# A change to a kernel

A Trainium2 kernel in Tile. Each change is traced through the code before it is run; then its result is given, and at the end why.

## The inputs

From the reference program:

~~~python
D_MODEL = 2048
BATCH = 1
SEQ = 256
DEPTH = 1
EPS = 1e-6
GLA_HEADS = 8
GLA_DV = D_MODEL // 2 // GLA_HEADS
GLA_DK = GLA_DV // 2
GLA_GATE_RANK = 16
GLA_GATE_NORMALIZER = 16.0
GLA_CHUNK = 64
MOBA_HEADS = 8
MOBA_HEAD_DIM = D_MODEL // 2 // MOBA_HEADS
MOBA_BLOCK = 256
MOBA_TOPK = 3
MOBA_QCHUNK = 32
ROPE_THETA = 500000.0
ROPE_DIMS = MOBA_HEAD_DIM // 4
PEER_HEADS = 8
PEER_N_KEYS = 128
PEER_N_EXPERTS = PEER_N_KEYS * PEER_N_KEYS
PEER_QUERY_DIM = 256
PEER_TOPK = 16
PEER_TOKEN_CHUNK = 128
IN_SPLITS = (GLA_HEADS * GLA_DK, GLA_HEADS * GLA_DK, GLA_HEADS * GLA_DV, GLA_HEADS * GLA_DV, GLA_GATE_RANK,
             MOBA_HEADS * MOBA_HEAD_DIM, MOBA_HEADS * MOBA_HEAD_DIM, MOBA_HEADS * MOBA_HEAD_DIM)
IN_WIDTH = sum(IN_SPLITS)
MIX_WIDTH = GLA_HEADS * GLA_DV + MOBA_HEADS * MOBA_HEAD_DIM
kernel_name = "hybrid_gla_moba_peer_adaln"
_drawn_inputs = setup_inputs
def setup_inputs(seed: int = 0) -> dict:
    key = jax.random.key(seed)
    ks = jax.random.split(key, 16)
    D = D_MODEL
    nrm = lambda k, shape, s: jax.random.normal(k, shape, jnp.float32) * s
    return {
        "x": nrm(ks[0], (BATCH, SEQ, D), 1.0),
        "c": nrm(ks[1], (BATCH, D), 1.0),
        "positions": jnp.broadcast_to(jnp.arange(SEQ, dtype=jnp.int32)[None, :], (BATCH, SEQ)),
        "w_ada": nrm(ks[2], (D, 6 * D), 0.5 * D ** -0.5),
        "b_ada": nrm(ks[3], (6 * D,), 0.01),
        "norm1_g": 1.0 + nrm(ks[4], (D,), 0.02),
        "w_in": nrm(ks[5], (D, IN_WIDTH), D ** -0.5),
        "gla_w_a2": nrm(ks[6], (GLA_GATE_RANK, GLA_HEADS * GLA_DK), GLA_GATE_RANK ** -0.5),
        "gla_b_a": nrm(ks[7], (GLA_HEADS * GLA_DK,), 0.1),
        "gla_norm_g": 1.0 + nrm(ks[8], (GLA_DV,), 0.02),
        "moba_q_norm_g": 1.0 + nrm(ks[9], (MOBA_HEAD_DIM,), 0.02),
        "moba_k_norm_g": 1.0 + nrm(ks[10], (MOBA_HEAD_DIM,), 0.02),
        "w_out": nrm(ks[11], (MIX_WIDTH, D), MIX_WIDTH ** -0.5),
        "norm2_g": 1.0 + nrm(ks[12], (D,), 0.02),
        "peer_w_q": nrm(ks[13], (D, PEER_HEADS * PEER_QUERY_DIM), D ** -0.5),
        "peer_sub_keys": nrm(ks[14], (PEER_HEADS, 2, PEER_N_KEYS, PEER_QUERY_DIM // 2), (PEER_QUERY_DIM // 2) ** -0.5),
        "peer_u": nrm(jax.random.fold_in(ks[15], 0), (PEER_N_EXPERTS, D), D ** -0.5),
        "peer_v": nrm(jax.random.fold_in(ks[15], 1), (PEER_N_EXPERTS, D), 1.0),
    }
def setup_inputs(seed=0):
    import zlib
    import numpy as np
    out = dict(_drawn_inputs(seed))
    spreads = {}
    factors = {'norm1_g': 3.979,
     'gla_b_a': 3.576,
     'gla_norm_g': 16.518,
     'moba_q_norm_g': 23.573,
     'moba_k_norm_g': 8.0,
     'norm2_g': 8.0}
    for name, (base, spread) in spreads.items():
        noise = np.random.default_rng([zlib.crc32(name.encode()), seed]).standard_normal(out[name].shape)
        drawn = base * np.exp(spread * noise) if base else spread * noise
        out[name] = __import__('jax').numpy.asarray(drawn.astype(out[name].dtype))
    for name, factor in factors.items():
        out[name] = (out[name] * factor).astype(out[name].dtype)
    return out
~~~

## The kernel

This version passes the check below. Parts that the changes do not touch are left out, as marked.

~~~python
import math
from contextlib import ExitStack
import numpy as np
import concourse.bass as bass
import concourse.tile as tile
from concourse import mybir
from concourse._compat import with_exitstack
F32 = mybir.dt.float32
F32R = mybir.dt.float32r
F16 = mybir.dt.float16
I32 = mybir.dt.int32
U32 = mybir.dt.uint32
AF = mybir.ActivationFunctionType
OP = mybir.AluOpType
# ... lines 15 to 17 left out
T = 256
KB = D // 128
EPS = 1e-6
NJ = 128
GROUPS = ((0, 16), (16, 24), (40, 24))
DENSE = 64
HEAD = 4
AHEAD = 22
EARLY = 8
ATLAST = 3
ROOM = 8
IDLE = 1
START = 2
SPLITS = 3
LOADS = 7
EARLYX = 4
WFIRST = 5
WMORE = 2
ON_V = (121,)
ANGLES = 12
SMALL = 2
# ... lines 39 to 46 stand in the diff
LAG = 2
SLOPE = 20
MORE = 42
GATE_SCALE = 4096.0
NEG = -3.0e38
MASKED = -1.0e30
def _pieces(value, bits, n):
    out, rest = [], value
    for _ in range(n - 1):
        e = math.floor(math.log2(abs(rest)))
        step = 2.0 ** (e - bits + 1)
        p = math.trunc(rest / step) * step
        out.append(p)
        rest -= p
    out.append(float(np.float32(rest)))
    return out
@with_exitstack
def hybrid_layer(ctx, tc, x, xt, c, pos, w_ada0, w_ada, w_gate, b_cols, n1g, w_in, w_ga, wa2, ba, gla_g, q_g, k_g,
                 w_out, n2g, w_q, keys, u, v, out, dbg=None):
    nc = tc.nc
    V, S, G, P = nc.vector, nc.scalar, nc.gpsimd, nc.tensor
# ... lines 68 to 74 left out
    def const(shape, dtype, name):
        return consts.tile(shape, dtype, name=name)
    ccol = const([128, KB], F32, "ccol")
    jp = const([128, 128], F32, "jp")
    G.iota(jp, pattern=[[1, 128]], base=0, channel_multiplier=-1, allow_small_or_imprecise_dtypes=True)
    ident = const([128, 128], F32, "ident")
    V.tensor_scalar(ident, jp, 0.0, None, op0=OP.is_equal)
# ... lines 82 to 84 left out
    G.iota(io2, pattern=[[1, 128], [0, 2]], base=0, channel_multiplier=0, allow_small_or_imprecise_dtypes=True)
    io16 = const([128, 16], F32, "io16")
    G.iota(io16, pattern=[[1, 16]], base=0, channel_multiplier=0, allow_small_or_imprecise_dtypes=True)
# ... lines 88 to 93 left out
    posi = const([128, 2], I32, "posi")
# ... lines 95 to 98 left out
        raw = pool.tile([128, width], F32, name="raw")
# ... lines 100 to 104 left out
    def rstd_of(pool, ss, n, width, tag):
        r = pool.tile([128, n], F32, name=tag, tag=tag)
        G.tensor_scalar(r, ss, 1.0 / width, EPS, op0=OP.mult, op1=OP.add)
        G.tensor_tensor(r, r, nhalf[:, :n], op=OP.pow)
        return r
    clock = {"PE": 0.0}
    def pe(out, lhs, rhs, **kw):
        clock["PE"] += rhs.free_size() / 1000 * (0.422 if rhs.dtype == F32R else 0.836)
        P.matmul(out, lhs, rhs, **kw)
    def mm3(ps, lh, ll, rh, rl, start, stop):
        pe(ps, lh, rh, start=start, stop=False)
        pe(ps, lh, rl, start=False, stop=False)
        pe(ps, ll, rh, start=False, stop=stop)
    sc = const([128, KB], F32, "sc")
    def ada_step(ch, b, acc, raw):
        for k in range(2):
# ... lines 121 to 124 left out
            else:
                V.scalar_tensor_tensor(acc, w, sc[:, kb:kb + 1], acc, op0=OP.mult, op1=OP.add)
# ... lines 127 to 129 left out
    def mod_of(m, n, acc, ps):
        for k in range(n):
            pe(ps[:, k:k + 1], acc[:, 128 * k:128 * (k + 1)], ones[:, 0:1], start=True, stop=True)
        V.tensor_tensor(mod[:, m:m + n], ps[:, 0:n], bcol[:, m:m + n], op=OP.add)
    def split_hi(r, pool=None, tag="hl"):
        t = (pool or hlp).tile([128, 2, 1024], F32R, name="hl", tag=tag)
        S.activation(t[:, 0], r, AF.Copy)
        return t
    def split_lo(r, t, eng):
        eng.tensor_tensor(t[:, 1], r, t[:, 0].bitcast(F32), op=OP.subtract)
# ... lines 140 to 142 left out
    def shifted(k0, n, zT, which):
        full = w4([128, n, T], "full")
        for k in range(n):
            V.tensor_scalar(full[:, k], zT[:, k], acol[:, which, k0 + k:k0 + k + 1],
                            mod[:, 48 * which + k0 + k:48 * which + k0 + k + 1], op0=OP.mult, op1=OP.add)
        return full
    def hi_of(full, t=None, k0=0, n=4):
        if t is None:
            t = hTp.tile([128, 2, 4, T], F32R, name="hT")
        S.activation(t[:, 0, k0:k0 + n], full, AF.Copy)
        return t
    def lo_of(full, t, k0=0, n=4):
        V.tensor_tensor(t[:, 1, k0:k0 + n], full, t[:, 0, k0:k0 + n].bitcast(F32), op=OP.subtract)
        return t
    def a_cols(which, k0, n=4):
        V.scalar_tensor_tensor(acol[:, which, k0:k0 + n], mod[:, 48 * which + 16 + k0:48 * which + 16 + k0 + n],
                               1.0, ncol[:, which, k0:k0 + n], op0=OP.add, op1=OP.mult)
# ... lines 160 to 163 left out
    adap = front.enter_context(tc.tile_pool(name="adap", bufs=3))
    c1 = front.enter_context(tc.tile_pool(name="c1", bufs=1))
    wk = front.enter_context(tc.tile_pool(name="wk", bufs=2))
    psA = front.enter_context(tc.tile_pool(name="psA", bufs=2, space=PSUM))
    def w4(shape, name, dtype=F32):
        return wk.tile(shape, dtype, name=name, tag="w4", bufs=3)
    def w2(shape, name, dtype=F32):
        return wk.tile(shape, dtype, name=name, tag="w2", bufs=3)
    def mm_ps(name="mm"):
        return psA.tile([128, 512], F32, name=name, tag="mm", bufs=3)
    def tp_ps(name="tp"):
        return psA.tile([128, 512], F32, name=name, tag="tp", bufs=2)
    def at_ps(name="at"):
        return psA.tile([128, 512], F32, name=name, tag="at", bufs=2)
    def big(name, slot):
        return pj.tile([128, 2048], F32, name=name, tag=f"pj{slot}")
    EN = mybir.EngineType
    ordered = ExitStack()
    ordered.enter_context(tc.manual_schedule(engines={EN.PE, EN.DVE, EN.Activation, EN.Pool}))
    def pair_of(name):
# ... lines 184 to 189 stand in the diff
    coming, due, ada = [], [], {"loaded": 0, "done": 0, "step": 0}
    def ada_load():
        if ada["loaded"] < len(columns):
            g, b = columns[ada["loaded"]]
            m, n = groups[g]
            coming.append((load((w_ada0[g, b] if n == 2 else w_ada[m // 4, b]), adap, 1024), m, n, b))
            ada["loaded"] += 1
    def ada_op():
        if not coming:
            return
        raw, m, n, b = coming.pop(0)
        w, nk = 128 * n, 8 // n
        if b == 0:
            ada["acc"] = psA.tile([128, 512], F32, name="acc", tag="acc", bufs=1)
        acc = ada["acc"][:, 0:w]
        for k in range(nk):
            kb = nk * b + k
# ... lines 207 to 209 left out
            elif kb < KB - 1:
                V.scalar_tensor_tensor(acc, part, sc[:, kb:kb + 1], acc, op0=OP.mult, op1=OP.add)
            else:
                total = adap.tile([128, 512], F32, name="total", bufs=2)
                V.scalar_tensor_tensor(total[:, 0:w], part, sc[:, kb:kb + 1], acc, op0=OP.mult, op1=OP.add)
                due.append((m, n, total, ada["done"], ada["step"]))
        ada["done"] += 1
        ada_load()
    def ada_ends(when=lambda done, step: True):
        while due and when(*due[0][3:]):
            m, n, total = due.pop(0)[:3]
            mod_of(m, n, total, tp_ps("ada_ps"))
    def ada_until(n):
        while ada["done"] < n:
# ... lines 224 to 226 left out
        ada_ends(lambda done, step: done < n)
# ... lines 228 to 234 left out
    raws, parts = [], []
    def w_load():
        if len(raws) < len(weights_in):
            kind, *at_ = weights_in[len(raws)][:4]
            raws.append(load(w_in[at_[1], at_[0], at_[2]] if kind == "in" else w_out[at_[0], at_[1]], rawp, 1024))
    def w_split(eng=G):
        if len(parts) < len(weights_in):
            parts.append(split(raws[len(parts)], eng))
# ... lines 243 to 251 left out
    cmask = c1.tile([128, 128], F32, name="cmask")
    V.tensor_scalar(cmask, jp, 0.0, MASKED, op0=OP.is_gt, op1=OP.mult)
    low = c1.tile([128, 128], F32, name="low")
    V.tensor_scalar(low, jp, 0.0, 0.0625, op0=OP.is_ge, op1=OP.mult)
    V.memset(low[0:64, 64:128], 0.0)
    upp = c1.tile([128, 128], F32, name="upp")
    V.tensor_scalar(upp, jp, 0.0, 0.0625, op0=OP.is_lt, op1=OP.mult)
    V.memset(upp[64:128, 0:64], 0.0)
    allow = c1.tile([128, 128], U32, name="allow")
    V.tensor_scalar(allow, low, 0.0, None, op0=OP.is_gt)
    zeros = c1.tile([128, 128], F32, name="zeros")
    V.memset(zeros, 0.0)
    chunk_of = c1.tile([128, 2], F32, name="chunk_of")
# ... lines 265 to 270 stand in the diff
    for tt in range(2):
        for hf in range(2):
            S.activation(w4([128, 1024], "sq"), xs[tt][:, 1024 * hf:1024 * (hf + 1)], AF.Square, accum_out=ss[tt][:, hf:hf + 1])
    rs = []
    for tt in range(2):
        V.tensor_tensor(ss[tt][:, 0:1], ss[tt][:, 0:1], ss[tt][:, 1:2], op=OP.add)
        for _ in range(2 - 2 * tt):
            ada_op()
        rs.append(rstd_of(wk, ss[tt][:, 0:1], 1, D, "rs"))
    for tt in range(2):
        S.activation(xs[tt], xs[tt], AF.Copy, scale=rs[tt])
    zTt = [hTp.tile([128, 2048], F32, name=name, tag="hT") for name in ("zTa", "zTb")]
    def turn_x(p2s):
        for p2 in p2s:
            ps = tp_ps()
            for k in range(2):
                for tt in range(2):
                    kb = 2 * p2 + k
                    P.transpose(ps[:, 256 * k + 128 * tt:256 * k + 128 * (tt + 1)], xs[tt][:, 128 * kb:128 * (kb + 1)], ident)
            S.activation(zTt[p2 // 4][:, 512 * (p2 % 4):512 * (p2 % 4 + 1)], ps, AF.Copy)
            yield
    for _ in turn_x(range(EARLYX)):
        pass
    while ada["done"] < 8:
        ada_op()
        if ada["done"] in (WFIRST, WFIRST + 1):
            w_load()
    h1 = [None] * 4
    def first_h(q, k0=0, n=4):
# ... lines 300 to 305 left out
        h1[q] = hi_of(full, h1[q], k0, n)
        yield
        lo_of(full, h1[q], k0, n)
# ... lines 309 to 312 left out
        w_load()
    run(first_h(0, 0, 2))
    parts.append(split(raws[0], V))
    w_split()
    wa2t = c1.tile([32, 512], F32, name="wa2t")
    glag = c1.tile([128, 128], F32, name="glag")
    qkg = c1.tile([128, 2, 32], F32, name="qkg")
    qkcol = c1.tile([128, 2], F32, name="qkcol")
    wga = w2([128, KB * 16], "wga")
    while ada["done"] < 10:
        ada_op()
# ... lines 324 to 341 stand in the diff
            D_.dma_start(out=qkg[:, i], in_=bass.AP(tensor=g.tensor, offset=g.offset, ap=[[0, 128], [1, 32]]))
# ... lines 343 to 388 stand in the diff
            for k in ks:
                ts, cs_ = slice(128 * tt, 128 * (tt + 1)), slice(512 * (k % 2), 512 * (k % 2 + 1))
                mm3(pss[tt], h1[q][:, 0, k, ts], h1[q][:, 1, k, ts], part[:, 0, cs_], part[:, 1, cs_],
                    first and k == ks[0], last and k == ks[1])
        if not last:
# ... lines 394 to 406 stand in the diff
                S.activation(o, pss[tt], AF.Copy)
# ... lines 408 to 418 stand in the diff
    scale = 128.0 ** -0.5
    def rope(tt, i):
        src, dst = ((mq, qT), (mk, kT))[i]
        s3 = src[:, 1024 * tt:1024 * (tt + 1)].rearrange("p (h d) -> p h d", h=8)
        sq = w4([128, 8, 128], "sq")
        S.activation(sq, s3, AF.Square)
        yield
        ss8 = wk.tile([128, 8], F32, name="ss8")
        V.tensor_reduce(ss8, sq, AX.X, OP.add)
        yield
        r = rstd_of(wk, ss8, 8, 128, "rs8")
        yield
        qn = w4([128, 8, 128], "qn")
        for h in range(8):
            S.activation(qn[:, h], s3[:, h], AF.Copy, scale=r[:, h:h + 1])
        yield
        rt = w2([128, 4, 8, 16], "rt")
        for j, half in enumerate((0, 1, 1, 0)):
            V.tensor_tensor(rt[:, j], qn[:, :, 16 * half:16 * (half + 1)],
# ... lines 438 to 443 stand in the diff
        for h4 in range(2):
            ps = tp_ps()
            for h in range(4):
                P.transpose(ps[:, 128 * h:128 * (h + 1)], qn[:, 4 * h4 + h], ident)
            S.activation(d3[:, 4 * h4:4 * h4 + 4, 128 * tt:128 * (tt + 1)],
                         ps.rearrange("p (h t) -> p h t", h=4), AF.Copy, scale=qkcol[:, i:i + 1])
    def attend(tt, h0):
        nk, nh = tt + 1, 4 // (tt + 1)
        ps = at_ps()
        for h in range(nh):
            pe(ps[:, 128 * nk * h:128 * nk * (h + 1)], qT[:, 256 * (h0 + h) + 128 * tt:256 * (h0 + h) + 128 * (tt + 1)],
                     kT[:, 256 * (h0 + h):256 * (h0 + h) + 128 * nk], start=True, stop=True)
        yield
        sm = w2([128, nh, 128 * nk], "sm")
        ps3 = ps.rearrange("p (h k) -> p h k", h=nh)
        if nk == 2:
            V.tensor_scalar(sm[:, :, 0:128], ps3[:, :, 0:128], scale, None, op0=OP.mult)
        V.scalar_tensor_tensor(sm[:, :, 128 * tt:], ps3[:, :, 128 * tt:], scale,
                               cmask[:, None, :].to_broadcast([128, nh, 128]), op0=OP.mult, op1=OP.add)
        mx = wk.tile([128, nh], F32, name="mx")
        V.tensor_reduce(mx, sm, AX.X, OP.max, negate=True)
        yield
        den = wk.tile([128, nh], F32, name="den")
        for h in range(nh):
# ... lines 468 to 474 stand in the diff
            for kt in range(nk):
                P.transpose(pt[:, 128 * (nk * h + kt):128 * (nk * h + kt + 1)], sm[:, h, 128 * kt:128 * (kt + 1)], ident)
        pT = w2([128, 512], "pT")
        S.activation(pT, pt, AF.Copy)
        yield
        po = at_ps()
        for h in range(nh):
            for kt in range(nk):
                pe(po[:, 128 * h:128 * (h + 1)], mv[:, 1024 * kt + 128 * (h0 + h):1024 * kt + 128 * (h0 + h + 1)],
                         pT[:, 128 * (nk * h + kt):128 * (nk * h + kt + 1)], start=kt == 0, stop=kt == nk - 1)
        yield
        mt = mixm[h0 // 4]
        po3 = po[:, 0:128 * nh].rearrange("p (h t) -> p h t", h=nh)
        hs, ts = slice(h0 % 4, h0 % 4 + nh), slice(128 * tt, 128 * (tt + 1))
        S.activation(mt[:, 0, hs, ts], po3, AF.Copy)
        V.tensor_tensor(mt[:, 1, hs, ts], po3, mt[:, 0, hs, ts].bitcast(F32), op=OP.subtract)
    gaT = c1.tile([32, T], F32, name="gaT")
    V.memset(gaT, 1.0)
    mixg = []
    def gate_silu():
        for tt in range(2):
            g2 = gg[:, 1024 * tt:1024 * (tt + 1)]
            S.activation(g2, g2, AF.Silu)
        yield
        for tt in range(2):
            g3 = gg[:, 1024 * tt:1024 * (tt + 1)].rearrange("p (h d) -> p h d", h=8)
# ... lines 501 to 512 stand in the diff
        pz = [at_ps("pz"), at_ps("pz")]
        for tt in range(2):
            pe(pz[tt], gaT[0:17, 128 * tt:128 * (tt + 1)], wa2t[0:17], start=True, stop=True)
        yield
        for tt in range(2):
            ku = quarter(tt, 3)
            S.activation(ku, pz[tt], AF.Abs)
            S.activation(ku, ku, AF.Exp, scale=-1.0)
        for tt in range(2):
            ku = quarter(tt, 3)
            S.activation(ku, ku, AF.Ln, bias=1.0)
        yield
        for tt in range(2):
            V.scalar_tensor_tensor(quarter(tt, 0), pz[tt], 0.0, quarter(tt, 3), op0=OP.min, op1=OP.subtract)
        yield
        pb = [at_ps("pb"), at_ps("pb")]
        for tt in range(2):
            pe(pb[tt], low, quarter(tt, 0), start=True, stop=True)
        yield
        for tt in range(2):
            S.activation(quarter(tt, 1), pb[tt], AF.Exp)
            S.activation(quarter(tt, 2), pb[tt], AF.Exp, scale=-1.0)
        yield
        pu = [at_ps("pu"), at_ps("pu")]
        for tt in range(2):
# ... lines 538 to 540 left out
        for tt in range(2):
# ... lines 542 to 544 left out
        for tt in range(2):
            S.activation(quarter(tt, 3), pu[tt], AF.Exp)
        for tt in range(2):
            pss = []
            for i in range(2):
                pss.append(tp_ps())
                for hp in range(4):
                    P.transpose(pss[i][:, 128 * hp:128 * (hp + 1)], quarter(tt, 1 + i)[:, 128 * hp:128 * (hp + 1)], ident)
# ... lines 553 to 556 left out
            for i in range(2):
                S.activation(gTT[:, 1024 * tt + 512 * i:1024 * tt + 512 * (i + 1)], pss[i], AF.Copy)
        pd = at_ps("pd")
        decs = wk.tile([128, 2, 8], F32, name="dec")
        for tt in range(2):
# ... lines 562 to 567 left out
        before = [states[0][:, 0], states[0][:, 1], states[1][:, 0], states[1][:, 1]]
        V.memset(before[0], 0.0)
        pas = []
        def scores(tt, par):
            pa = at_ps("pa")
            qdT, kdT = gTT[:, 1024 * tt:1024 * tt + 512], gTT[:, 1024 * tt + 512:1024 * (tt + 1)]
            rows = slice(64 * par, 64 * par + 64)
            for h in range(4):
                cols = slice(128 * h, 128 * (h + 1))
                pe(pa[:, cols], kdT[rows, cols], qdT[rows, cols], start=True, stop=True)
            return pa
        def masked(tt, par, pa):
            am = quarter(tt, par)
            V.memset(am, 0.0)
            V.copy_predicated(am.rearrange("p (h l) -> p h l", h=4), allow[:, None, :].to_broadcast([128, 4, 128]),
                              pa.rearrange("p (h l) -> p h l", h=4))
        def update(cc):
            tt, trow = cc // 2, slice(64 * (cc % 2), 64 * (cc % 2 + 1))
            pup = tp_ps("pup")
            for hh in range(8):
                rows = slice(64 * (hh % 2), 64 * (hh % 2) + 64)
                pe(pup[rows, 128 * (hh // 2):128 * (hh // 2 + 1)], quarter(tt, 3)[trow, 64 * hh:64 * (hh + 1)],
                         gv[trow, 1024 * tt + 128 * hh:1024 * tt + 128 * (hh + 1)], start=True, stop=True)
            return pup
        def updated(cc, pup):
            for hp in range(4):
                hs, dc = slice(128 * hp, 128 * (hp + 1)), 2 * hp + cc % 2
                V.scalar_tensor_tensor(before[cc + 1][:, hs], before[cc][:, hs], decs[:, cc // 2, dc:dc + 1], pup[:, hs],
                                       op0=OP.mult, op1=OP.add)
        def read(tt):
            qdT = gTT[:, 1024 * tt:1024 * tt + 512]
            po_ = [at_ps("po0"), at_ps("po1")]
            for hh in range(8):
                par, slot = hh % 2, hh // 2
                rows, ocol = slice(64 * par, 64 * par + 64), slice(128 * slot, 128 * (slot + 1))
                for cc in range(2):
                    pe(po_[par][64 * cc:64 * (cc + 1), ocol], qdT[rows, 128 * slot + 64 * cc:128 * slot + 64 * (cc + 1)],
                             before[2 * tt + cc][rows, ocol], start=True, stop=False)
# ... lines 606 to 608 left out
        def taken(tt, po_):
            oo = w4([128, 8, 128], "oo")
            sq = ges[tt][:, 0:1024].rearrange("p (h d) -> p h d", h=8)
            for par in range(2):
                o3 = po_[par].rearrange("p (h d) -> p h d", h=4)
                S.activation(oo.rearrange("p (h b) d -> p b h d", b=2)[:, par], o3, AF.Copy)
                S.activation(sq.rearrange("p (h b) d -> p b h d", b=2)[:, par], o3, AF.Square)
            return oo, sq
        def normed(tt, oo, sq):
            ss8 = wk.tile([128, 8], F32, name="ss8")
            V.tensor_reduce(ss8, sq, AX.X, OP.add)
            yield
# ... lines 621 to 627 stand in the diff
                for h in range(4):
                    P.transpose(ps[:, 128 * h:128 * (h + 1)], oo[:, 4 * h4 + h], ident)
                p3 = ps.rearrange("p (h t) -> p h t", h=4)
                ts = slice(128 * tt, 128 * (tt + 1))
                S.activation(mixg[h4][:, 0, :, ts], p3, AF.Copy)
                V.tensor_tensor(mixg[h4][:, 1, :, ts], p3, mixg[h4][:, 0, :, ts].bitcast(F32), op=OP.subtract)
        pas = [scores(0, 0)]
        pups = update(0)
        yield
        masked(0, 0, pas[0])
        updated(0, pups)
# ... lines 639 to 674 left out
    def residual():
        for n in range(4):
            S.dma_start(out=x2T[:, 4 * n:4 * (n + 1)], in_=xt[n].rearrange("p (k t) -> p k t", k=4))
        yield
    def out_project(half, fb, part):
        mix = (mixm, mixg)[half]
        ps = mm_ps()
        for kb in range(8):
            cs_, m = slice(128 * kb, 128 * (kb + 1)), mix[kb // 4]
            mm3(ps[:, 0:T], part[:, 0, cs_], part[:, 1, cs_], m[:, 0, kb % 4], m[:, 1, kb % 4], kb == 0, kb == 7)
        def after():
            if half == 0:
                ada_until(72 + 8 * (fb // 4))
            V.scalar_tensor_tensor(x2T[:, fb], ps[:, 0:T], mod[:, 32 + fb:33 + fb], x2T[:, fb], op0=OP.mult, op1=OP.add)
            if half == 1:
                active.append(squares(fb))
        return None, after
    def squares(fb):
        if fb % 2 == 0:
            held["sq"] = w2([128, 2, T], "sq2")
        sq = held["sq"][:, fb % 2]
        S.activation(sq, x2T[:, fb], AF.Square)
        yield
        yield
        if fb == 0:
# ... lines 700 to 706 stand in the diff
    active, late, at = [], None, 0
    while len(parts) < SPLITS:
        w_split()
    for step, it in enumerate(items):
        ada["step"] = step
        ada_ends(lambda done, ended: step >= ended + LAG or len(due) > 1)
        if it:
            while len(raws) < min(len(weights_in), at + LOADS):
                w_load()
            w_split(V if step in ON_V else G)
            nxt = (project if it[0] == "in" else out_project)(*it[1:], parts[at])
            at += 1
        else:
# ... lines 720 to 726 stand in the diff
        early, late = nxt or (None, None)
        if early:
            early()
    if late:
        late()
    for g in active:
        run(g)
    if dbg:
        for i, m in enumerate(mixg + mixm):
            dump(f"mix{i}", m.bitcast(F32))
    ktile = big("keys", 4)
    S.dma_start(out=ktile, in_=keys)
    selt = big("sel", 5)
    rs = []
    for tt in range(2):
        r = wk.tile([128, 1], F32, name="rs", tag="rs")
        V.tensor_scalar(r, sums2[tt][:, 0:1], 1.0 / D, EPS, op0=OP.mult, op1=OP.add)
        G.tensor_tensor(r, r, nhalf[:, :1], op=OP.pow)
# ... lines 745 to 748 left out
    for tt in range(2):
        V.tensor_scalar(dg[:, 128 * tt:128 * (tt + 1)], ident, rs[tt], None, op0=OP.mult)
    rows = at_ps("rows")
    pe(rows[:, 0:T], ones, dg, start=True, stop=True)
    h2 = []
    for q in range(4):
# ... lines 755 to 758 left out
        for k in range(4):
            kb = 4 * q + k
            V.scalar_tensor_tensor(full[:, k], x2T[:, kb], acol[:, 1, kb:kb + 1], rows[:, 0:T],
                                   op0=OP.mult, op1=OP.mult)
            S.activation(t[:, 0, k], full[:, k], AF.Identity, bias=mod[:, 48 + kb:49 + kb])
        for k in range(4):
            kb = 4 * q + k
            V.scalar_tensor_tensor(t[:, 1, k], full[:, k], mod[:, 48 + kb:49 + kb], t[:, 0, k].bitcast(F32),
                                   op0=OP.add, op1=OP.subtract)
# ... lines 768 to 771 left out
        for tt in range(2):
# ... lines 773 to 776 left out
    for tt in range(2):
        flat = spread[tt].rearrange("j i t -> (j i t)").rearrange("(p r n) -> p r n", p=128, n=640)
        blank += [(flat[:, r].rearrange("p (a b) -> p a b", a=5), zeros[:, None, :].to_broadcast([128, 5, 128])) for r in range(13)]
# ... lines 780 to 787 left out
    def q_head(h, mid=None):
# ... lines 789 to 791 left out
        for cc, hf in order:
            if h == 0 or hf == 0:
                for f in ((hf,) if h == 0 else range(2)):
                    if h > 0:
                        blank_out()
                    parts[cc, f] = split(load(w_q[2 * h + cc, f], rawp, 1024), (G, V)[cc * f])
            if hf == 0:
                pq[cc] = mm_ps("pq")
        runs = [(cc, 4 * i) for i in range(4) for cc in range(2)] if h == 0 else [(cc, 4 * i) for cc in range(2) for i in range(4)]
        for cc, k0 in runs:
            for kb in range(k0, k0 + 4):
                pt_ = parts[cc, kb // 8]
                cs_ = slice(128 * (kb % 8), 128 * (kb % 8 + 1))
                hq = h2[kb // 4]
                mm3(pq[cc][:, 0:T], pt_[:, 0, cs_], pt_[:, 1, cs_], hq[:, 0, kb % 4], hq[:, 1, kb % 4], kb == 0, kb == KB - 1)
            if mid and (cc, k0) == (0, 4):
                mid()
            if k0 == 12:
                S.activation(qt[:, cc], pq[cc][:, 0:T], AF.Copy)
# ... lines 811 to 813 left out
    def halves(h, qt, pair):
        indf = pair[1]
        val = wk.tile([128, 2, 2, 16], F32, name="val")
        for tt in range(2):
            ps = at_ps("sps")
            for cc in range(2):
                P.matmul(ps[:, 128 * cc:128 * (cc + 1)], qt[:, cc, 128 * tt:128 * (tt + 1)],
# ... lines 821 to 824 left out
            S.activation(sv, ps[:, 0:256].rearrange("p (c k) -> p c k", c=2), AF.Copy)
# ... lines 826 to 837 left out
        G.tensor_tensor(cf[:, :, 0:16], val[:, :, 1], val[:, :, 0, 0:1].to_broadcast([128, 2, 16]), op=OP.add)
        for tt in range(2):
            G.tensor_tensor(cf[:, tt, 16:72].rearrange("p (a b) -> p a b", a=7), val[:, tt, 0, 1:8, None].to_broadcast([128, 7, 8]),
                            val[:, tt, 1:2, 0:8].to_broadcast([128, 7, 8]), op=OP.add)
        G.tensor_tensor(cf[:, :, 72:80], val[:, :, 0, 8:16], val[:, :, 1, 0:1].to_broadcast([128, 2, 8]), op=OP.add)
# ... lines 843 to 845 left out
        for tt in range(2):
# ... lines 847 to 852 left out
    def pick(h, pair):
# ... lines 854 to 861 left out
        G.tensor_scalar(t0, row, 9.0, None, op0=OP.is_ge)
        G.tensor_tensor(t0, t0, col, op=OP.mult)
        G.tensor_scalar(t1, row, 1.0, 8.0, op0=OP.is_equal, op1=OP.mult)
        G.tensor_tensor(row, row, t0, op=OP.add)
        G.tensor_tensor(col, col, t0, op=OP.subtract)
        G.tensor_scalar(row, row, 1.0, 0.0, op0=OP.subtract, op1=OP.max)
        G.tensor_tensor(col, col, t1, op=OP.add)
        eqs = []
        for tt in range(2):
            for cc in range(2):
                eq = w2([128, 2, 16, 16], "eq")
                V.tensor_tensor(eq, ab[:, cc, 32 * tt:32 * (tt + 1)].rearrange("p (h k) -> p h k", h=2)[:, :, :, None].to_broadcast([128, 2, 16, 16]),
                                sixteen[:, None, None, :].to_broadcast([128, 2, 16, 16]), op=OP.is_equal)
                G.tensor_tensor(eq, eq, indf[:, tt, cc, :, None, :].to_broadcast([128, 2, 16, 16]), op=OP.mult)
                eqs.append((eq, sel[:, tt, cc, 16 * h:16 * (h + 2)].rearrange("p (h k) -> p h k", h=2)))
        return eqs
    def picked(eqs):
        for eq, o in eqs:
            V.tensor_reduce(o, eq, AX.X, OP.add)
# ... lines 881 to 883 left out
    def u_half(j, hf):
        return split(load(u[j, :, 1024 * hf:1024 * (hf + 1)], rawp, 1024), G if j < EARLY else V)
    def u_steps(j, place, parts=None):
        pa = place("pa")
        for kb in range(KB):
            if kb % 8 == 0:
                part = parts[kb // 8] if parts else u_half(j, kb // 8)
            cs_ = slice(128 * (kb % 8), 128 * (kb % 8 + 1))
            hq = h2[kb // 4]
            mm3(pa[:, 0:T], part[:, 0, cs_], part[:, 1, cs_], hq[:, 0, kb % 4], hq[:, 1, kb % 4], kb == 0, kb == KB - 1)
# ... lines 894 to 900 left out
    def u_wide(j, pa, parts):
        for kb in range(KB):
            part, cs_ = parts[kb // 8], slice(128 * (kb % 8), 128 * (kb % 8 + 1))
            hq = h2[kb // 4]
            if kb == KB - 1:
                pe(pa[:, 0:T], part[:, 1, cs_], hq[:, 0, kb % 4], start=False, stop=False)
            pe(pa.rearrange("p (s t) -> p s t", s=2), part[:, 0, cs_], hq[:, :, kb % 4], start=kb == 0, stop=kb == KB - 1)
            if kb < KB - 1:
                pe(pa[:, 0:T], part[:, 1, cs_], hq[:, 0, kb % 4], start=False, stop=False)
        def add():
            both = dk.tile([128, T], F32, name="both", tag="wf")
            V.tensor_copy(both, pa[:, 0:T])
            V.tensor_tensor(both, both, pa[:, T:2 * T], op=OP.add)
            S.activation(gel_of(j), both, AF.Gelu)
        return add
    kept = dram.tile([2, 128, 2048], F32, name="kept")
    ctx.enter_context(tc.manual_schedule(engines={mybir.EngineType.PE}))
# ... lines 918 to 932 left out
    for h in range(8):
# ... lines 934 to 936 left out
        else:
            for j in range(ATLAST):
                u_block(j, mm_ps)
        if h in (1, 2):
            tt = h - 1
            for n in range(4):
                ps = tp_ps("back")
                for k in range(4):
                    P.transpose(ps[:, 128 * k:128 * (k + 1)], x2T[:, 4 * n + k, 128 * tt:128 * (tt + 1)], ident)
                if n % 2 == 0:
                    back = w4([128, 1024], "back")
                S.activation(back[:, 512 * (n % 2):512 * (n % 2 + 1)], ps, AF.Copy)
# ... lines 949 to 952 left out
    for j in range(ATLAST, EARLY):
        u_block(j, mm_ps)
    rank(8)
    picked(eqs)
    for tt in range(2):
        ex = wk.tile([128, 8, 16], F32, name="ex")
        V.tensor_tensor(ex, tv[tt], tv[tt][:, :, 0:1].to_broadcast([128, 8, 16]), op=OP.subtract)
        S.activation(ex, ex, AF.Exp)
        den = wk.tile([128, 8], F32, name="ss8")
        V.tensor_reduce(den, ex, AX.X, OP.add)
        V.reciprocal(den, den)
        V.tensor_tensor(sel[:, tt, 2].rearrange("p (h k) -> p h k", h=8), ex,
                        den[:, :, None].to_broadcast([128, 8, 16]), op=OP.mult)
        jm = wk.tile([128, 128], F32, name="jm")
        G.tensor_scalar(jm, sel[:, tt, 1], float(DENSE - 1), 0.0, op0=OP.subtract, op1=OP.max)
        ip = wk.tile([128, 128], F32, name="ip")
        G.tensor_scalar(ip, sel[:, tt, 0], 128.0, jp[:, 0:1], op0=OP.mult, op1=OP.subtract)
        V.scalar_tensor_tensor(place[:, tt], jm, 16384.0, ip, op0=OP.mult, op1=OP.add)
        G.tensor_copy(worth[:, tt], sel[:, tt, 2])
        ps = tp_ps("selT")
        for i in range(3):
            P.transpose(ps[:, 128 * i:128 * (i + 1)], sel[:, tt, i], ident)
        ts = slice(128 * tt, 128 * (tt + 1))
        V.tensor_copy(idx[:, :, ts], ps[:, 0:256].rearrange("p (c t) -> p c t", c=2))
        g_, (hi_, lo_) = ps[:, 256:384].rearrange("p (a b) -> p a b", b=2), (ghl[:, 64 * tt:64 * (tt + 1), i] for i in range(2))
        V.tensor_scalar(hi_, g_, GATE_SCALE, None, op0=OP.mult)
        V.scalar_tensor_tensor(lo_, g_, GATE_SCALE, hi_, op0=OP.mult, op1=OP.subtract)
# ... lines 980 to 983 left out
    dk = ctx.enter_context(tc.tile_pool(name="dk", bufs=2, reuse_waits="tile"))
# ... lines 985 to 992 left out
    def gates_of(n):
        if n not in gates:
            if n % 2:
                gates[n] = [(0, 16, hTp.tile([128, 16, T], F32, name="G", tag="x2", bufs=1)),
                            (16, 8, pj.tile([128, 8, T], F32, name="G", tag="pj5"))]
            else:
                gates[n] = [(0, 24, gp.tile([128, 24, T], F32, name="G", tag="G"))]
        return gates[n]
    def gate_of(j):
        n = group_of[j]
        k = j - GROUPS[n][0]
        return next(t[:, k - k0] for k0, nk, t in gates_of(n) if k0 <= k < k0 + nk)
    def g_hot(n, t0, nt):
# ... lines 1006 to 1009 left out
        V.tensor_tensor(eqj, io2[:, None, j0:j0 + nj].to_broadcast(shape),
                        two(idx[:, 1, t0:t0 + nt])[:, :, None, :].to_broadcast(shape), op=OP.is_equal)
        shape = [128, nt // 2, 2, nj, 2]
        p2 = dk.tile(shape, F16, name="p2")
        V.tensor_tensor(p2, eqj[:, :, None].to_broadcast(shape),
                        ghl[:, t0 // 2:(t0 + nt) // 2, :, None, :].to_broadcast(shape), op=OP.mult)
        p1 = []
        for t8 in range(nt // 8):
            shape = [128, 4, 128, 2]
            p1.append(dk.tile(shape, F16, name="p1"))
            V.tensor_tensor(p1[-1], io2[:, None].to_broadcast(shape),
                            two(idx[:, 0, t0 + 8 * t8:t0 + 8 * (t8 + 1)])[:, :, None, :].to_broadcast(shape), op=OP.is_equal)
        return n, t0, nt, p1, p2
    def g_mm(hot, tag):
        n, t0, nt, p1, p2 = hot
        pg = bank(tag, "pg", (128, nt, 2, GROUPS[n][1]))
        for t in range(nt):
            P.matmul(pg[:, t].rearrange("p s j -> p (s j)"), p1[t // 8][:, t % 8 // 2, :, t % 2],
# ... lines 1028 to 1030 left out
    def g_sum(n, t0, nt, pg):
        for k0, nk, t in gates_of(n):
            nk = min(nk, GROUPS[n][1] - k0)
            if nk > 0:
                V.tensor_reduce(t[:, 0:nk, t0:t0 + nt], pg[:, :, :, k0:k0 + nk].rearrange("p t s j -> p j t s"), AX.X, OP.add)
    for k in range(128):
        for tt in range(2):
            flat = spread[tt].rearrange("j i (t o) -> (j i t) o", o=1)
            G.indirect_dma_start(flat, bass.IndirectOffsetOnAxis(ap=place[:, tt, k:k + 1], axis=0), worth[:, tt, k:k + 1], None,
                                 compute_op=OP.add)
# ... lines 1041 to 1046 left out
    steps, total, done = rest(), 8 * (AHEAD - 1 - EARLY), 0
    for ch in range(16):
        g_sum(*g_mm(g_hot(0, 16 * ch, 16), ("rot", "out31")[ch % 2]))
        while done < total * (ch + 1) // 16:
            next(steps)
            done += 1
# ... lines 1053 to 1060 left out
        raw = load(v[j, :, 1024 * hf:1024 * (hf + 1)], rawp, 1024)
        parts[j, hf] = split_hi(raw, *((pj, f"pj{2 + (2 * j + hf) % 3}") if j < NJ - 1 else ()))
        return raw
    def weights(j, raw):
# ... lines 1065 to 1070 left out
        S.activation(wt[:, 0], wf, AF.Copy)
        split_lo(raw, parts[j, 0], V)
        V.tensor_tensor(wt[:, 1], wf, wt[:, 0].bitcast(F32), op=OP.subtract)
        wts[j] = wt
    calls = {}
    for n in range(1, len(GROUPS)):
# ... lines 1077 to 1081 left out
        for i, step in enumerate(steps):
            calls[step] = todo[len(todo) * i // len(steps):len(todo) * (i + 1) // len(steps)]
            assert len(calls[step]) <= 2
    light = [j for j in range(14, NJ - 20) if len(calls.get(j, ())) < 2]
    ada_at = {light[i * len(light) // 32]: i for i in range(32)}
    def pieces(step):
        c = calls.get(step, [])
# ... lines 1089 to 1108 left out
    for j in range(NJ - 1):
        gate_load(j + 4)
        raws = [v_hi(j, 1)]
        u_prep(j + AHEAD)
        if j + 2 < NJ:
            raws.append(v_hi(j + 1, 0))
# ... lines 1115 to 1123 left out
        if j - 1 in ada_at and ada_at[j - 1] % 8 == 7:
            ada_end(20 + ada_at[j - 1] // 8, ada["acc"], bank("rot", "ada_ps"))
        q = j - (NJ - 14)
        if j == NJ - 16:
            last = gp.tile([128, 3, 2048], F32, name="back", tag="G")
# ... lines 1129 to 1131 left out
        if 0 <= q < 4:
            dg = dk.tile([128, 512], F32, name="ada_acc", bufs=1)
            for k in range(4):
                V.tensor_scalar(dg[:, 128 * k:128 * (k + 1)], ident, mod[:, 80 + 4 * q + k:81 + 4 * q + k], None, op0=OP.mult)
            ps = bank("A", "g2")
            P.matmul(ps, ones, dg, start=True, stop=True)
            S.activation(gate2[:, 512 * q:512 * (q + 1)], ps, AF.Copy)
        split_lo(raws[0], parts[j, 1], V)
# ... lines 1140 to 1143 left out
        for i, (n, tt) in enumerate(order):
# ... lines 1145 to 1149 left out
            rs, ts = slice(512 * (n % 2), 512 * (n % 2 + 1)), slice(128 * tt, 128 * (tt + 1))
            for j_, w_ in js:
                pt_ = parts[j_, n // 2]
                mm3(ps, w_[:, 0, ts], w_[:, 1, ts], pt_[:, 0, rs], pt_[:, 1, rs], st and j_ == j, sp and j_ == js[-1][0])
            if (n, tt) in acc:
                if j == 0:
                    V.tensor_copy(acc[n, tt], ps)
                else:
                    V.tensor_tensor(acc[n, tt], acc[n, tt], ps, op=OP.add)
            if j == NJ - 2:
                ns = slice(512 * n, 512 * (n + 1))
# ... lines 1161 to 1164 left out
                (G, V)[i % 2].tensor_tensor(f, f, back[tt][:, ns], op=OP.add)
# ... lines 1166 to 1168 left out
            if i == 1 and j + 2 < NJ and not later:
                weights(j + 1, raws[1])
            if i == 3 and later:
                g_sum(*later)
                weights(j + 1, raws[1])
# ... lines 1174 to 1177 left out
        if j == NJ - 3:
            raws = [v_hi(NJ - 1, hf) for hf in range(2)]
            weights(NJ - 1, raws[0])
            split_lo(raws[1], parts[NJ - 1, 1], V)
        if j in ada_at:
            n, b = divmod(ada_at[j], 8)
            if b == 0:
                ada["acc"] = dk.tile([128, 512], F32, name="ada_acc", bufs=1)
            ada_step(n, b, ada["acc"], load(w_gate[n, b], rawp, 1024))
def layout(inputs):
    a = {k: np.asarray(v) for k, v in inputs.items()}
    cc = np.ascontiguousarray
    cols = lambda t: cc(t.reshape(-1, 128).T)
    w_in = a["w_in"]
    main = np.concatenate([w_in[:, 3088:6160], w_in[:, 0:3072]], axis=1)
# ... lines 1193 to 1230 left out
~~~

## The check

Each version is built for the chip and then run in the instruction-level simulator with its race detector on. The run must end, and the outputs must be finite and agree with the reference within bounds. A version can fail by a data race, a semaphore race, a deadlock, NaN or inf, wrong values, a read of memory that it has not written, or a refusal by the build. The simulator fills memory that was never written with NaN and refuses most reads of bytes that still belong to an earlier tile. Tile gives a tile its slot at its first write; tiles of one tag take their slots in the order in which the code first writes them, while other ready work may be reordered; a deadlock over slots is found when the kernel is built. The race detector takes semaphore waits and drains, with what follows from them, as order. Queue order serves between TensorE's matmuls and transposes, except in the row-tile case below; on another engine it does not order a compute instruction's write after an earlier compute instruction's read, whatever the distance. It also counts as data races, when nothing orders them, two engines on one PSUM bank and 32-partition quadrant, reads included; two matmuls from different row tiles of one tiling mode into one bank and quadrant; and two Pool instructions in which different Q7 cores both read or both write the same 16 partitions, the cores being counted from each operand's start partition. A wait on an engine's compute instruction covers its earlier compute instructions. Most reads of SBUF or PSUM bytes last written under another tensor's name are refused, padding included.

## Change 1, to the kernel above

~~~diff
--- before.py
+++ after.py
@@ -39,8 +39,8 @@
 FIRST_COLS = ((0, 2), (16, 2), (2, 2), (18, 2))
 FIRSTS = (7, 20, 41, 54)
 ROPES = (65, 66, 69, 73)
-ATTENDS = (76, 79, 79, 83, 85, 86)
-GLA = 90
+ATTENDS = (77, 80, 80, 84, 86, 87)
+GLA = 92
 SILU = 98
 RESID = 88
 LEAD = -30
@@ -184,6 +184,7 @@
         t = hTp.tile([128, 2, 2048], F32, name=name, tag="x2", bufs=1)
         return [t[:, 0], t[:, 1]]
     nc.sync.dma_start(out=ccol, in_=c)
+    nc.sync.dma_start(out=posi, in_=pos)
     chunks = [0, 4, 1, 5, 2, 6, 3, 7, 8, 9, 10, 11, 12, 16, 13, 17, 14, 18, 15, 19]
     groups = list(FIRST_COLS) + [(4 * ch, 4) for ch in chunks[2:]]
     columns = [(g, b) for g, (_, n) in enumerate(groups) for b in range(2 * n)]
@@ -265,6 +266,29 @@
     V.memset(chunk_of, 0.0)
     V.memset(chunk_of[0:64, 0:1], 0.0625)
     V.memset(chunk_of[64:128, 1:2], 0.0625)
+    cs = c1.tile([128, 2, 2, 16], F32, name="cs")
+    tabs = c1.tile([128, 2, 2, 4, 16], F32, name="tabs")
+    freq = c1.tile([128, 16], F32, name="freq")
+    fr = np.power(np.float32(500000.0), -np.arange(16, dtype=np.float32) * np.float32(2.0 / 32))
+    for i in range(16):
+        G.memset(freq[:, i:i + 1], float(fr[i]))
+    posf = c1.tile([128, 2], F32, name="posf")
+    ang = c1.tile([128, 2, 2, 16], F32, name="ang")
+    kk = c1.tile([128, 2, 2, 16], F32, name="kk")
+    magic = 1.5 * 2.0 ** 23
+    def reduce_by(a, k, period, bits, n):
+        V.tensor_scalar(k, a, 1.0 / period, magic, op0=OP.mult, op1=OP.add)
+        V.tensor_scalar(k, k, magic, None, op0=OP.subtract)
+        for p in _pieces(period, bits, n):
+            V.scalar_tensor_tensor(a, k, -p, a, op0=OP.mult, op1=OP.add)
+    V.tensor_copy(posf, posi)
+    for tt in range(2):
+        V.tensor_scalar(ang[:, tt, 1], freq, posf[:, tt:tt + 1], None, op0=OP.mult)
+    reduce_by(ang[:, :, 1], kk[:, :, 1], 2 * math.pi * 4096, 7, 4)
+    reduce_by(ang[:, :, 1], kk[:, :, 1], 2 * math.pi, 10, 3)
+    V.tensor_scalar(ang[:, :, 0], ang[:, :, 1], math.pi / 2, None, op0=OP.add)
+    reduce_by(ang[:, :, 0], kk[:, :, 0], 2 * math.pi, 10, 3)
+    V.tensor_scalar(ang, ang, 3.1415925, -3.1415925, op0=OP.min, op1=OP.max)
     ss = [wk.tile([128, 2], F32, name="ssh") for _ in range(2)]
     for i in range(START):
         ada_op()
@@ -324,18 +348,13 @@
         w_load()
     nc.sync.dma_start(out=wga, in_=w_ga)
     gahl = c1.tile([128, 2, KB * 16], F32R, name="gahl")
-    ga = c1.tile([128, 2, 16], F32, name="ga")
     def small_loads():
         D_ = nc.sync
-        D_.dma_start(out=posi, in_=pos)
         S.activation(gahl[:, 0], wga, AF.Copy)
         yield
-        V.tensor_copy(posf, posi)
         V.tensor_tensor(gahl[:, 1], wga, gahl[:, 0].bitcast(F32), op=OP.subtract)
         D_.dma_start(out=wa2t[0:16], in_=wa2)
         D_.dma_start(out=wa2t[16:17], in_=ba)
-        for tt in range(2):
-            G.tensor_scalar(ang[:, tt, 1], freq, posf[:, tt:tt + 1], None, op0=OP.mult)
         yield
         D_.dma_start(out=glag, in_=bass.AP(tensor=gla_g.tensor, offset=gla_g.offset, ap=[[0, 128], [1, 128]]))
         for i, g in enumerate((q_g, k_g)):
@@ -343,46 +362,23 @@
             D_.dma_start(out=qkcol[:, i:i + 1], in_=bass.AP(tensor=g.tensor, offset=g.offset, ap=[[1, 128], [1, 1]]))
         yield
         D_.dma_start(out=ncol[:, 1], in_=n2g)
-    cs = c1.tile([128, 2, 2, 16], F32, name="cs")
-    tabs = c1.tile([128, 2, 2, 4, 16], F32, name="tabs")
-    freq = c1.tile([128, 16], F32, name="freq")
-    fr = np.power(np.float32(500000.0), -np.arange(16, dtype=np.float32) * np.float32(2.0 / 32))
-    for i in range(16):
-        G.memset(freq[:, i:i + 1], float(fr[i]))
-    posf = c1.tile([128, 2], F32, name="posf")
-    ang = c1.tile([128, 2, 2, 16], F32, name="ang")
-    kk = c1.tile([128, 2, 2, 16], F32, name="kk")
-    magic = 1.5 * 2.0 ** 23
-    def reduce_by(a, k, period, bits, n):
-        V.tensor_scalar(k, a, 1.0 / period, magic, op0=OP.mult, op1=OP.add)
-        V.tensor_scalar(k, k, magic, None, op0=OP.subtract)
-        for p in _pieces(period, bits, n):
-            V.scalar_tensor_tensor(a, k, -p, a, op0=OP.mult, op1=OP.add)
-    def angle_steps():
-        reduce_by(ang[:, :, 1], kk[:, :, 1], 2 * math.pi * 4096, 7, 4)
-        yield
-        reduce_by(ang[:, :, 1], kk[:, :, 1], 2 * math.pi, 10, 3)
-        yield
-        V.tensor_scalar(ang[:, :, 0], ang[:, :, 1], math.pi / 2, None, op0=OP.add)
-        yield
-        reduce_by(ang[:, :, 0], kk[:, :, 0], 2 * math.pi, 10, 3)
-        yield
-        V.tensor_scalar(ang, ang, 3.1415925, -3.1415925, op0=OP.min, op1=OP.max)
-        yield
+    def table_steps():
         S.activation(cs, ang, AF.Sin)
         yield
         V.memset(qkcol[0:32], 1.0)
         for i in range(2):
             for j, (c_, g_) in enumerate(((0, 0), (1, 1), (0, 1), (1, 0))):
-                V.tensor_tensor(tabs[:, i, :, j], cs[:, :, c_], qkg[:, i:i + 1, 16 * g_:16 * (g_ + 1)].to_broadcast([128, 2, 16]), op=OP.mult)
+                G.tensor_tensor(tabs[:, i, :, j], cs[:, :, c_], qkg[:, i:i + 1, 16 * g_:16 * (g_ + 1)].to_broadcast([128, 2, 16]), op=OP.mult)
             yield
-        yield
     mq, mk, mv, gqk, gv, gg = [big(n, i) for i, n in enumerate(("mq", "mk", "mv", "gqk", "gv", "gg"))]
     held = {}
+    def in_ps(name="mm"):
+        held["turn"] = held.get("turn", -1) + 1
+        return (mm_ps if held["turn"] % 5 < 3 or ada["step"] >= ATTENDS[0] - 3 else at_ps)(name)
     def project(q, n, hf, group, part):
         first, last = (q, hf) == group[0], (q, hf) == group[-1]
         if first:
-            held["ps"] = [mm_ps(), mm_ps()]
+            held["ps"] = [in_ps(), in_ps()]
         pss = held["ps"]
         ks = range(2 * hf, 2 * hf + 2)
         for tt in range(2):
@@ -394,13 +390,12 @@
             return None
         pga = None
         if n == 7:
-            pga = mm_ps("pga")
+            pga = in_ps("pga")
             rows = [(q_, k) for q_, hf_ in group for k in range(2 * hf_, 2 * hf_ + 2)]
-            for tt in range(2):
-                for q_, k in rows:
-                    ts, cs_ = slice(128 * tt, 128 * (tt + 1)), slice(16 * (4 * q_ + k), 16 * (4 * q_ + k + 1))
-                    mm3(pga[:, 16 * tt:16 * (tt + 1)], h1[q_][:, 0, k, ts], h1[q_][:, 1, k, ts], gahl[:, 0, cs_], gahl[:, 1, cs_],
-                        (q_, k) == rows[0], (q_, k) == rows[-1])
+            for q_, k in rows:
+                cs_ = slice(16 * (4 * q_ + k), 16 * (4 * q_ + k + 1))
+                mm3(pga[0:16, 0:T], gahl[:, 0, cs_], gahl[:, 1, cs_], h1[q_][:, 0, k], h1[q_][:, 1, k],
+                    (q_, k) == rows[0], (q_, k) == rows[-1])
         def after(tt):
             o = (mq, mk, mv, gqk, gv, gg)[n // 2][:, 1024 * tt + 512 * (n % 2):1024 * tt + 512 * (n % 2 + 1)]
             if q == 0 and hf == 0:
@@ -408,11 +403,10 @@
             else:
                 V.tensor_tensor(o, o, pss[tt], op=OP.add)
             if tt and pga is not None:
-                p3 = pga[:, 0:32].rearrange("p (t r) -> p t r", t=2)
                 if q == 0 and hf == 0:
-                    V.tensor_copy(ga, p3)
+                    V.tensor_copy(gaT[0:16], pga[0:16, 0:T])
                 else:
-                    V.tensor_tensor(ga, ga, p3, op=OP.add)
+                    V.tensor_tensor(gaT[0:16], gaT[0:16], pga[0:16, 0:T], op=OP.add)
         return (lambda: after(0)), (lambda: after(1))
     qT, kT = pair_of("qk")
     mixm = [hTp.tile([128, 2, 4, T], F32R, name="mixm", tag="hT") for _ in range(2)]
@@ -438,6 +432,7 @@
                             tabs[:, i, tt, j:j + 1].to_broadcast([128, 8, 16]), op=OP.mult)
         V.tensor_tensor(qn[:, :, 0:16], rt[:, 0], rt[:, 1], op=OP.subtract)
         V.tensor_tensor(qn[:, :, 16:32], rt[:, 2], rt[:, 3], op=OP.add)
+        yield
         yield
         yield
         d3 = dst.rearrange("p (h t) -> p h t", h=8)
@@ -468,7 +463,8 @@
             S.activation(sm[:, h], sm[:, h], AF.Exp, bias=mx[:, h:h + 1], accum_out=den[:, h:h + 1])
         yield
         V.reciprocal(den, den)
-        V.tensor_tensor(sm, sm, den[:, :, None].to_broadcast([128, nh, 128 * nk]), op=OP.mult)
+        for h in range(nh):
+            S.activation(sm[:, h], sm[:, h], AF.Copy, scale=den[:, h:h + 1])
         yield
         pt = tp_ps()
         for h in range(nh):
@@ -501,12 +497,6 @@
             V.tensor_tensor(g3, g3, glag[:, None, :].to_broadcast([128, 8, 128]), op=OP.mult)
             yield
     def gla():
-        pgT = tp_ps("pgT")
-        for tt in range(2):
-            P.transpose(pgT[0:16, 128 * tt:128 * (tt + 1)], ga[:, tt], ident)
-        yield
-        V.tensor_copy(gaT[0:16], pgT[0:16, 0:T])
-        yield
         ges, gTT = [big("ge", 0), None], big("gTT", 1)
         ges[1] = big("ge", 2)
         quarter = lambda tt, i: ges[tt][:, 512 * i:512 * (i + 1)]
@@ -621,7 +611,8 @@
             r = rstd_of(wk, ss8, 8, 128, "rs8")
             V.tensor_tensor(oo, oo, gg[:, 1024 * tt:1024 * (tt + 1)].rearrange("p (h d) -> p h d", h=8), op=OP.mult)
             yield
-            V.tensor_tensor(oo, oo, r[:, :, None].to_broadcast([128, 8, 128]), op=OP.mult)
+            for h in range(8):
+                S.activation(oo[:, h], oo[:, h], AF.Copy, scale=r[:, h:h + 1])
             yield
             for h4 in range(2):
                 ps = tp_ps()
@@ -700,7 +691,7 @@
             sums2.extend(at_ps("ss2") for _ in range(2))
         for tt in range(2):
             pe(sums2[tt][:, 0:1], sq[:, 128 * tt:128 * (tt + 1)], ones[:, 0:1], start=fb == 0, stop=fb == KB - 1)
-    begins = [(SMALL, small_loads()), (ANGLES, angle_steps()), (1, turn_x(range(EARLYX, 8))), (GLA, gla()), (SILU, gate_silu()), (RESID, residual())]
+    begins = [(SMALL, small_loads()), (ANGLES, table_steps()), (1, turn_x(range(EARLYX, 8))), (GLA, gla()), (SILU, gate_silu()), (RESID, residual())]
     begins += zip(FIRSTS, (first_h(0, 2, 2), first_h(1), first_h(2), first_h(3)))
     begins += zip(ROPES, [rope(i % 2, i // 2) for i in range(4)])
     begins += zip(ATTENDS, [attend(*a) for a in ((0, 0), (0, 4), (1, 0), (1, 2), (1, 4), (1, 6))])
@@ -720,7 +711,8 @@
             nxt = None, None
         if late:
             late()
-        while coming and 1.456 * (len(raws) + ada["loaded"]) + LEAD < clock["PE"] + (SLOPE * step + MORE * max(0, step - 58)) / 100:
+        most = ada["done"] + 2
+        while coming and ada["done"] < most and 1.456 * (len(raws) + ada["loaded"]) + LEAD < clock["PE"] + (SLOPE * step + MORE * max(0, step - 58)) / 100:
             ada_op()
         active += [g for at_, g in begins if at_ == step]
         active = [g for g in active if next(g, g) is not g]
~~~

### Trace

1. The diff, hunk by hunk.
- Constants: `ATTENDS` moves by +1 throughout and `GLA` goes 90→92.
- `posi` is loaded at the start.
- The tiles `cs, tabs, freq, posf, ang, kk` (pool `c1`) are declared before `ss`, with the angle reduction straight-line on V. `ga` is removed.
- `small_loads` loses the posi load, the copy and the G products. `angle_steps` becomes `table_steps`, and the products into `tabs` move from V to G.
- `in_ps` rotates project banks over `mm` (3) and `at` (2).
- `pga` becomes [16, 256], with `gahl` stationary and h1 moving. `after` writes `gaT[0:16]` directly.
- `rope` gains one yield.
- The `den` and `r` multiplications move to S with a per-partition scale.
- `gla` drops the transpose and two yields.
- Ada ops are capped at two per step.

2. Tables. Who writes each input first? `posi` comes from the sync DMA, `posf` from `V.tensor_copy(posf, posi)`, `freq` from sixteen G memsets covering columns 0..15. `ang[:, tt, 1]` is written for both tt before `reduce_by`, which writes `kk[:, :, 1]` before reading it. `ang[:, :, 0]` is written by the `math.pi / 2` add, and `kk[:, :, 0]` by its own first `tensor_scalar`. The final clamp covers all of `ang`. The arithmetic and its order are as before. The scalar `posf[:, tt:tt + 1]` is [128,1] F32, legal on V. The waits that go with the removed G products are replaced by tile dependencies on the same tiles.

3. `table_steps`. Its calls fall at steps 12, 13, 14 and 15. `small_loads` starts at 2, so `qkg` and `qkcol` are loaded by step 4, and `V.memset(qkcol[0:32], 1.0)` follows that DMA. The G products read SBUF only (`cs`, `qkg`), with partitions starting at 0, so each Q7 core keeps its own 16 partitions. The first reader of `tabs` is rope 65 at its fifth call, step 69. Closed by those numbers.

4. New `pga`. In `mm3(pga[0:16, 0:T], gahl[:, 0, cs_], gahl[:, 1, cs_], h1[q_][:, 0, k], h1[q_][:, 1, k], ...)` the contraction is over 128 partitions, stationary width 16, moving width 256, output 16×256 fp32 = 1 KiB of one bank. The result is gate rank by token, which is what the removed transpose produced. The terms hi·hi, hi·lo and lo·hi are preserved. One accumulation group owns the bank: `start` at the first row, `stop` at the last. Its quadrant is 0; V reads only rows 0..15, all written.

5. `gaT`. Is it defined and filled before `after` runs? The closure is called only from the items loop, and `V.memset(gaT, 1.0)` precedes that loop. The (0,0) group copies, later groups add, and row 16 stays 1.0 for the bias. `gla` reads `gaT[0:17]` at step 92. The item list is left out, but the previous version read the completed `ga` at step 90, so the n == 7 sums were already in the trace earlier than that.

6. Bank rotation. Turns 0,1,2 are `mm`, 3,4 `at`, 5,6,7 `mm`. A group takes two tiles, three with `pga`. `early()` reads pss[0] in the step of the last part, and `late()` reads pss[1] and `pga` after the next project is issued. At most 3 old plus 2 new tiles exist, against 5 slots. After the switch to `mm` only, a new request can wait on `late()`, but that V work depends only on matmuls already ahead on PE. No cycle.

7. Can a project tile in `at` block attend 77? It would if a group started at step ≤73 had parts at or after 77. The switch is at `ATTENDS[0] - 3` = 74. A group of up to four parts started at 73 ends at 76, and its `late()` at 77 comes before the active generators. The group lengths are left out; with 12 column blocks and ropes at 65 and 69, up to four parts fits the constants.

8. Rope, now eight calls. Rope 65 transposes at 72, 66 at 73, 69 at 76, 73 at 80. Attend 77, for (0,0), needs qT and kT of tt 0: ready at 72 and 76. The attends at 80 include (1,0), which needs kT of tt 1; rope 73 stands earlier in `active`, so its write is traced first. Tag `w4` (3 slots): at step 69 the live tiles are qn of 65, qn of 66 and sq of 69, exactly three. At 72 rope 65 finishes before rope 69's qn is written; at 76 rope 69 finishes before rope 73's qn. It holds.

9. Attend against gla. The last attend, 87, runs scores 87, sm 88, exp 89, scaling 90, pT 91, po 92, mix 93. `gla` asks for two `at` banks for pz at 92. Previously the last po was read at 92 before pz; now po of attend 87 is still held. Attend 86's po is read at 92, freeing one slot; pz[1] waits for the S and V reads of po at step 93. Does V or S first need PE work that sits behind pz[1]? `early()` of 92 and `late()` of 93 read matmuls ahead of pz. The exposed case is `ada_ends` at step 93: `mod_of` puts a matmul behind pz[1] and its V add before the V read of po. That would be a cycle, and needs a column finished at exactly step 91 (`LAG` = 2).

10. Estimate of that case. With an item every step, the PE clock at the step-91 test is about 92·2.593 + 5.19 + 4.3 = 248.0; adding 18.2 + 13.86 − 30 gives 250.1, /1.456 = 171.8, minus 98 raws = 73.8, so loaded 74 and, with three loads ahead, done 71. Columns end at 16 + 8k, so 72 would be reached at step 92 and its `mod_of` falls at 94, after the read. Idle steps in the hidden list would push it later. The margin is one step, and the prologue counts are unseen.

11. Slots reused by gla. `ges[1]` takes pj2, which was mv. The last mv read is po at 92, traced before gla; the first write is the Abs at 93, after it. `mixm` is finished at 93, before the 96 input parts can be through.

12. S scalings. `sm[:, h]` is multiplied in place by `den[:, h:h + 1]`, and `oo[:, h]` by `r[:, h:h + 1]` after the V product; ScalarE takes [128,1] scale operands and Copy computes scale·in. Every head is covered (nh, and 8), so values agree. `den` is complete before `reciprocal`; at most two attends have it live (steps 82–83), matching `wk`'s two.

13. Ada cap. `most = ada["done"] + 2` only delays work; `ada_until(72 + ...)` still forces completion before `mod[:, 32 + fb]` is read.

14. Weighing. No certain fault follows from the printed lines. The riskiest new access is pz[1] waiting on the po of attend 87. It closes because `late()` and attend 87's reads at step 93 need nothing behind pz on PE, provided no ada column ended at 91, which the estimate narrowly supports. The forecast is a pass, with a build deadlock as the leading alternative.

Verdict before the run: it passes the check (chance of passing: 77 in 100).

### Result

The version deadlocked.

~~~text
DeadlockException: Deadlock detected!
Tile pz_3132 (needed by I-3134, InstMatmult from kernel.py::113) is waiting for a slot of tag 'at' of pool 'psA' (bufs=2); all of that tag's slots are held by at_3123, pz_3131.
Tile raw_3160 (needed by I-3161, InstDMACopy from kernel.py::103) is waiting for a slot of tag 'raw' (without tag= or offset=, a tile's tag is its name) of pool 'adap' (bufs=3); all of that tag's slots are held by raw_3077, raw_3115, raw_3119.
If the tiles on a line above must be live at the same time, raise bufs= for their tag or give some of them another tag.
  line 1219, in kernel: with tile.TileContext(nc) as tc:
~~~

## Trying a fix

Step 9 found this cycle; only step 10's margin was wrong. `at_3123` is attend 87's po, `pz_3132` is `pz[1]`, and `raw_3160` is the step-93 ada load whose vector work is stuck. A column likely ended at 91. Requesting pz after po's step-93 reads removes the dependence on `LAG`.

~~~diff
--- before.py
+++ after.py
@@ -41,5 +41,5 @@
 ROPES = (65, 66, 69, 73)
 ATTENDS = (77, 80, 80, 84, 86, 87)
-GLA = 92
+GLA = 93
 SILU = 98
 RESID = 88
@@ -512,5 +512,4 @@
             ku = quarter(tt, 3)
             S.activation(ku, ku, AF.Ln, bias=1.0)
-        yield
         for tt in range(2):
             V.scalar_tensor_tensor(quarter(tt, 0), pz[tt], 0.0, quarter(tt, 3), op0=OP.min, op1=OP.subtract)
~~~

At 93 attend 87 stands earlier in `active`, so both reads of po, and any `mod_of` before them, are traced before `pz`. Dropping the yield after the Ln keeps `pb` at 95 and everything later in `gla` where change 1 had it; V waits only for earlier S work. The remaining risks are another slot cycle in the left-out tail that this one hid, or a left-out use of `GLA`. A pass is likely. Chance of passing: 77 in 100.

The patched version passed the check.

The run confirms that the two edits together let the build order everything and keep the values right. It tests neither alone, and the patched version was not run on a chip. The patch cures the cycle, giving up one step for `pz` and the separate call for the `min` product. Three corrections. "Only step 10's margin was wrong" passes over step 14, which rested on it. The stuck vector work is that on `raw_3077`, whose slot the load of `raw_3160` waits for, not work on `raw_3160` itself. "V waits only for earlier S work" omits that V also reads `pz[tt]`, written by PE.

## Why change 1 failed

Step 9 names the cycle. The rule that decides it comes from the code and the message: the engines are manually ordered, and a tile's slot is freed only after its last read, so a request on PE that needs that slot must not stand ahead of work that this read needs.

Before the change the last attend began at 86. Its `po` was written in step 91 and its reads were traced in step 92, before a `gla` begun at 90 reached `pz` on its third call. After it, `po` and `pz` are both requested in step 92, and the reads of `po` are traced in step 93.

The message does not name `mod_of`, but the stuck load points to it. In the printed code of step 93, its add is the only V work ahead of the op on `raw_3077` that needs a matmul behind `pz[1]`, and that op stands ahead of V's read of `po`.

On a chip. The build stops while the instructions are being ordered, so no program exists and nothing reaches a chip.

The trace in hindsight. Step 9 found the exact cycle; step 10 dismissed it through a sign error. The test is `1.456 * (len(raws) + ada["loaded"]) + LEAD < clock["PE"] + ...` with `LEAD = -30`. Moving `LEAD` across adds 30, while the trace wrote "adding 18.2 + 13.86 − 30".

With its own clock of 248.0, the bound is about 310.1. Divided by 1.456 that is 213; less 98 raws leaves 115 loaded, and with three loads ahead 112 are done. Since 112 = 16 + 8·12, this estimate has a column ending exactly in step 91. The same count gives one op in step 91 and two in step 92, which fits the loads held in the message.

The trace got 71 done and called one step a margin. Step 14 then rested on that estimate. Even without the slip, a one-step margin with unseen prologue counts could not close a cycle already shown. Step 9 also observed that the earlier schedule had read the last `po` before `pz`, and step 14 gave that lost protection no weight. The patched version restores that order by asking for `pz` at 93, after the reads.

To carry over. When a change moves users of a shared slot tag on manually ordered engines, check whether each tile's last reads are traced before the next request that needs its slot. A later read is still sound if neither it nor anything queued ahead of it needs work queued behind that request. Where that turns on the step of other work, compute the step with every constant's sign checked.
